# A change to a kernel

A Trainium2 kernel in raw Bass. Each change is traced through the code before it is run; then its result is given, and at the end why.

## The inputs

From the reference program:

~~~python
D_MODEL = 1024
BATCH = 1
SEQ = 256
DEPTH = 2
N_META = 16
EPS = 1e-6
SSD_D_INNER = 2 * D_MODEL
SSD_HEAD_DIM = 64
SSD_HEADS = SSD_D_INNER // SSD_HEAD_DIM
SSD_GROUPS = 8
SSD_HPG = SSD_HEADS // SSD_GROUPS
SSD_STATE = 128
SSD_CONV = 4
SSD_CHUNK = 128
SSD_CONV_DIM = SSD_D_INNER + 2 * SSD_GROUPS * SSD_STATE
SSD_IN_DIM = SSD_D_INNER + SSD_CONV_DIM + SSD_HEADS
MLA_HEADS = 16
MLA_NOPE = 64
MLA_ROPE = 32
MLA_V = 64
MLA_QK = MLA_NOPE + MLA_ROPE
MLA_Q_RANK = 384
MLA_KV_RANK = 256
MLA_IN_DIM = MLA_Q_RANK + MLA_KV_RANK + MLA_ROPE
ROPE_THETA = 10000.0
ATTN_BLOCK = 128
D_FF = 4 * D_MODEL
N_SSD_LAYERS = (DEPTH + 1) // 2
N_MLA_LAYERS = DEPTH // 2
N_MEM = 256
RMS_EPS = 1e-6
N_SUBNORMS = 6
ML_HEADS = 4
ML_QK_DIM = D_MODEL // 2 // ML_HEADS
ML_V_DIM = D_MODEL // ML_HEADS
ML_CHUNK = 64
ML_GATE_CAP = 15.0
ML_IN_WIDTH = 2 * ML_HEADS * ML_QK_DIM + 2 * D_MODEL + 2 * ML_HEADS
SB_HEADS = 16
SB_HEAD_DIM = D_MODEL // SB_HEADS
SB_BLOCK = 128
XA_HEADS = 4
def setup_inputs(seed=0):
    out = dict(first_inputs(seed))
    for name, value in second_inputs(seed + 1).items():
        if name != "x":
            out[name + "_2"] = value
    return out
def setup_inputs(seed=0):
    import zlib
    import numpy as np
    out = dict(_drawn_inputs(seed))
    spreads = {}
    factors = {'ssd_norm': 2.672,
     'mla_q_a_norm': 8.0,
     'mla_kv_a_norm': 8.0,
     'mla_q_norm': 8.0,
     'mla_k_norm': 8.0,
     'mem_norm_gain_2': 28.159,
     'ml_head_gain_2': 51.136,
     'norm_gains_2': 4.818}
    for name, (base, spread) in spreads.items():
        noise = np.random.default_rng([zlib.crc32(name.encode()), seed]).standard_normal(out[name].shape)
        drawn = base * np.exp(spread * noise) if base else spread * noise
        out[name] = __import__('jax').numpy.asarray(drawn.astype(out[name].dtype))
    for name, factor in factors.items():
        out[name] = (out[name] * factor).astype(out[name].dtype)
    return out
~~~

## The kernel

This version passes the check below. Parts that the changes do not touch are left out, as marked.

~~~python
from contextlib import ExitStack
import concourse.bass as bass
from concourse import mybir
ALU = mybir.AluOpType
ACT = mybir.ActivationFunctionType
AX = mybir.AxisListType
F32 = mybir.dt.float32
F32R = mybir.dt.float32r
T1 = 272
T2 = 256
NMETA = 16
TILES = [(0, 16), (16, 128), (144, 128)]
LATENT = (3, 4, 5, 0, 1, 2)
QUART = [(0, 6), (6, 6), (12, 5), (17, 5)]
LOGS = "natural_log_exp_and_others"
EXPS = "exp_and_others"
# ... lines 17 to 23 stand in the diff
               ("qan", 3), ("kvan", 2), ("qn", 1), ("kn", 1), ("kn1", 1), ("memn", 8), ("ng", 96), ("gatb", 1),
               ("hg", 8)]:
    COLS[_n] = (_at, _w)
    _at += _w
NCOL = _at
NFIRST = COLS["ntge"][0]
KC = {
    "dt": 8, "ssd": 8, "ssdo": 8, "up0": 8, "down0": 8, "up1": 8, "down1": 8,
# ... lines 32 to 40 left out
def make_plan():
    p = [("dt", 0, 0)]
    p += [("ssd", 0, m) for m in range(48)]
    p += [("ssdo", r, m) for r in range(2) for m in range(8)]
# ... lines 45 to 69 left out
PLAN = make_plan()
AT = {b: i for i, b in enumerate(PLAN)}
MEMBANK = {("xkv0", 8): 3, ("xkv0", 9): 4, ("xkv0", 10): 5, ("xkv0", 11): 6, ("xkv0", 12): 3, ("xkv0", 13): 4,
         ("xkv1", 8): 3, ("xkv1", 9): 4, ("xkv1", 14): 3, ("xkv1", 15): 4}
NORMS = {"mix0": ("lnmix", 0, 0, T1), "mlp0": ("lnmlp", 0, 0, T1), "mla": ("lnmix", 1, 0, T1),
         "mlp1": ("lnmlp", 1, NMETA, T2), "ml": ("ng", 0, NMETA, T2), "xa0": ("ng", 2, NMETA, T2),
         "ffn0": ("ng", 4, NMETA, T2), "sb": ("ng", 6, NMETA, T2), "xa1": ("ng", 8, NMETA, T2),
# ... lines 77 to 92 left out
    def then_inc(self, sem, n):
        return self
class Queue:
    def __init__(self, eng):
        self.eng, self.seen, self.i, self.fed, self.tab, self.root = eng, {}, 0, 0, "", None
    def wait_ge(self, sem, n):
        if self.eng is None:
            return
        assert n >= 1, sem.name
        if self.seen.get(sem.name, 0) < n:
            self.seen[sem.name] = n
            self.eng.wait_ge(sem, n)
# ... lines 105 to 109 left out
    def matmul(self, o, l, r, start, stop, skip=False):
        return self.eng.matmul(o, l, r, start=start, stop=stop, skip_group_check=skip) if self.eng else Nothing()
    def transpose(self, o, i, ident):
        return self.eng.transpose(o, i, ident) if self.eng else Nothing()
    def activation(self, o, i, f, scale=1.0, bias=0.0, accum=None):
        if self.eng is None:
            return Nothing()
        if accum is None:
            return self.eng.activation(o, i, f, bias=bias, scale=scale)
        return self.eng.activation(o, i, f, bias=bias, scale=scale, accum_out=accum)
# ... lines 120 to 124 left out
    def tt(self, o, a, b, op):
        return self.eng.tensor_tensor(o, a, b, op) if self.eng else Nothing()
# ... lines 127 to 144 left out
    def mset(self, o, v):
        return self.eng.memset(o, v) if self.eng else Nothing()
# ... lines 147 to 152 left out
def build_program(nc, cpack, xin, memin, W, out):
    with ExitStack() as ctx:
        def sb(name, shape, dt=F32):
            return ctx.enter_context(nc.sbuf_tensor(name, shape, dt))
# ... lines 157 to 159 left out
        def sig(name):
            sigs.append(Sig(sem(name)))
            return sigs[-1]
        cp = sb("cp", [128, NCOL])
        def cc(name, i=0, w=None, p0=0, p1=128):
            a, full = COLS[name]
            return cp[p0:p1, a + i:a + i + (full - i if w is None else w)]
        X = sb("X", [128, 8, T1])
        HNH = sb("HNH", [128, 8, T1], F32R)
        HNL = sb("HNL", [128, 8, T1], F32R)
        ASH = sb("ASH", [128, 16, T1], F32R)
        ASL = sb("ASL", [128, 16, T1], F32R)
        RAW = sb("RAW", [128, NRAW, 1024])
        WH = sb("WH", [128, NWS, 1024], F32R)
        WL = sb("WL", [128, NWS, 1024], F32R)
        SCR = sb("SCR", [128, 16128])
        Rbuf = sb("Rbuf", [128, 6, T1])
        SQ = sb("SQ", [128, 8, T1])
        TMP = sb("TMP", [128, 8, T1])
        MX2 = sb("MX2", [128, 16])
        RM = sb("RM", [128, T2])
        banks = [ctx.enter_context(nc.psum_tensor(f"pb{i}", [128, 512], F32)) for i in range(8)]
# ... lines 182 to 204 left out
        use = sig("block_done")
# ... lines 206 to 212 left out
        def act_split(q, i):
            while q.fed < min(i + LEAD + 1, len(PLAN)):
                j = q.fed
                q.fed += 1
                n = KC[PLAN[j][0]] * 128
                q.wait_ge(s_raw[j % NRAW], 16 * (j // NRAW + 1))
                if j >= NWS:
                    q.wait_ge(*use[j - NWS])
                q.activation(WH[:, j % NWS, 0:n], RAW[:, j % NRAW, 0:n], ACT.Copy).then_inc(*hi(j))
        def dve_split(q, i):
            while q.fed < min(i + LEAD_LO + 1, len(PLAN)):
                j = q.fed
                q.fed += 1
                n = KC[PLAN[j][0]] * 128
                q.wait_ge(*hi[j])
                q.tt(WL[:, j % NWS, 0:n], RAW[:, j % NRAW, 0:n], WH[:, j % NWS, 0:n].bitcast(F32),
                     ALU.subtract).then_inc(*lo(j))
        def load(q, j):
            name, r, m = PLAN[j]
            if j >= NRAW:
                q.wait_ge(*lo[j - NRAW])
            q.dma(RAW[:, j % NRAW, 0:KC[name] * 128], W[name][r, m]).then_inc(s_raw[j % NRAW], 16)
        def bank_of(i):
# ... lines 236 to 242 stand in the diff
            return (eva if act else evd)[i]
        def pe_bank_free(q, i):
            name, r, m = PLAN[i]
            if name == "wqb":
# ... lines 247 to 249 left out
                else:
                    q.wait_ge(*eva[AT["wk", 0, 7]])
            elif name == "mlao" and m < 3:
                q.wait_ge(*qsq[7])
# ... lines 254 to 261 stand in the diff
            elif i > AT["mlin", 0, 23]:
                q.wait_ge(*evicted(max(j for j in range(i - 12, i) if bank_of(j) is bank_of(i))))
            elif i >= 3:
                q.wait_ge(*evicted(i - 3))
# ... lines 266 to 270 left out
        def pe_chunks(q, i, T, xs, k0, k1):
            o = bank_of(i)[:, 0:T]
            kc = KC[PLAN[i][0]]
# ... lines 274 to 283 left out
        def act_block(q, name, r, m, T):
            i = q.block(name, r, m)
            act_split(q, i)
            return i, bank_of(i)[:, 0:T]
        def dve_block(q, name, r, m, T):
            i = q.block(name, r, m)
            dve_split(q, i)
            return i, bank_of(i)[:, 0:T]
# ... lines 292 to 329 left out
        def pool_pair(q, key, c, T):
            if c % 2 and c < 6:
                q.wait_ge(*square[key, c])
                q.tt(SQ[:, c - 1, 0:T], SQ[:, c - 1, 0:T], SQ[:, c, 0:T], ALU.add).then_inc(*pair(key, c // 2))
        def pool_chain(q, key, c, T):
            if 0 < c < CHAINED[key]:
# ... lines 336 to 338 left out
                q.tt(SQ[:, 0, 0:T], SQ[:, 0, 0:T], SQ[:, c, 0:T], ALU.add).then_inc(*added(key, c))
# ... lines 340 to 342 left out
        def act_table(q, key, r, T, D, free=None, eps=None):
# ... lines 344 to 347 left out
            q.activation(r, SUMS[0:r.shape[0], 0:T], ACT.Ln, 1.0 / D,
                         cc("eps", 0, 1, 0, r.shape[0]) if eps is None else eps).then_inc(*lnr(key))
            q.wait_ge(*lnr[key])
            q.activation(r, r, ACT.Exp, -0.5).then_inc(*rough(key))
        def dve_newton(q, key, r, ss, D, ready, eps=1e-6):
# ... lines 353 to 357 left out
            q.stt(w, ss, eps * D, r, ALU.add, ALU.mult).then_inc(*nw(key, 0))
# ... lines 359 to 361 left out
            q.stt(r, w, 1.5, r, ALU.add, ALU.mult).then_inc(*rms(key))
        def act_norm(q, key, c, ready, free, d=None):
# ... lines 364 to 368 left out
            q.activation(HNH[:, c, 0:T] if d is None else d, x, ACT.Copy, cc(gname, gi * 8 + c, 1)).then_inc(*high(key, c))
            act_square(q, key, c, x, T, ready)
        def dve_norm(q, key, c, h=None, d=None):
            gname, gi, t0, T = NORMS[key]
            if h is None:
# ... lines 374 to 376 left out
        def act_part(q, tag, c, dst, src, free, *ready, scale=1.0):
# ... lines 378 to 381 left out
            q.activation(dst, src, ACT.Copy, scale).then_inc(*ah(tag, c))
# ... lines 383 to 397 left out
        xdd = carve(2, 256)
        btk = carve(2, 128)
        EE = carve(2, 512)
# ... lines 401 to 408 stand in the diff
        dtd, dta = sig("dt_dve"), sig("dt_act")
        dtp = sig("dt_pe")
        ident, tap, tanh, silu = sig("conv_base"), sig("conv_tap"), sig("tanh"), sig("silu")
        prep_b, prep_a = sig("prep_b"), sig("prep_a")
        cbd, xdtd, xddd, btkd = sig("cb_masked"), sig("xdt"), sig("xdd"), sig("bt")
        cex, cem = sig("c_decay"), sig("c_scaled")
        rel, dexp, weighed = sig("decay_relu"), sig("decay_exp"), sig("weighed")
        yps, sps = sig("y_ps"), sig("state_ps")
        sta0, stv, sta1 = sig("state0"), sig("state1_decayed"), sig("state1")
        ytake, gated, vrow = sig("y_taken"), sig("y_gated"), sig("y_normed")
        def ssd_channel(n):
# ... lines 420 to 425 stand in the diff
            return evd[1 + n] if n < FIRST else use[1 + n]
# ... lines 427 to 433 stand in the diff
            return o, L, (3 * g + i) % 2
        def before(g, i, n):
            p = 3 * g + i - n
# ... lines 437 to 451 left out
        def pe_prepare(q, g, i):
# ... lines 453 to 456 left out
            if p is None:
                q.wait_ge(*dtd["to_end", 1])
                q.wait_ge(*dta["dec"])
            else:
                q.wait_ge(*(btkd[p] if p[1] < 2 else xdtd[p]))
            q.wait_ge(*silu[6 * g + 3])
            q.matmul(b[0:L, 0:L], G[:, 2, o:o + L], G[:, 3, o:o + L], True, True)
            q.transpose(b[0:L, 128:256], G[:, 0, o:o + L], cc("ident"))
            t = q.transpose(b[0:L, 256:384], G[:, 1, o:o + L], cc("ident"))
            if i < 2:
                t = q.transpose(b[0:L, 384:512], G[:, 2, o:o + L], cc("ident"))
# ... lines 468 to 481 stand in the diff
                q.wait_ge(*ytake[p])
            q.wait_ge(*weighed[g, i])
            q.wait_ge(*xdtd[g, i])
            if i:
                q.wait_ge(*(sta0[g] if i == 1 else sta1[g]))
                q.wait_ge(*cem[g, i])
            for h in range(4):
                o_ = yb[64 * (h % 2):64 * (h % 2) + 64, 128 * (h // 2):128 * (h // 2) + L]
                t = q.matmul(o_, xdt[0:L, z, 64 * h:64 * h + 64], E4[0:L, h, 0:L], True, i == 0)
                if i:
                    t = q.matmul(o_, STA[:, i - 1, 64 * h:64 * h + 64], CE[:, 128 * h:128 * h + 128], False, True)
            t.then_inc(*yps(g, i))
            if i < 2:
                if i:
                    q.wait_ge(*sta0[g])
                elif g:
                    q.wait_ge(*sta1[g - 1])
                q.wait_ge(*btkd[g, i])
                q.wait_ge(*xddd[g, i])
                q.matmul(sbk[:, 0:256], btk[:, i, :], xdd[:, i, :], True, True).then_inc(*sps(g, i))
# ... lines 502 to 507 left out
        def pe_ssd_core(q, g, k):
# ... lines 509 to 519 left out
            elif k == 11:
                pe_group_sums(q, ("ssd", g), g % 2, T1, rms["ssd", g - 1] if g else rms["mix0"])
        def pe_ssd(q):
# ... lines 523 to 531 left out
            for n in range(48):
                pe_block(q, "ssd", 0, n, T1, raw if n < FIRST else xs)
# ... lines 534 to 537 left out
            ax = as_chunks("ssd", 0, 16, T1)
            for m in range(8):
                for g, k in ssd_cores(48 + m):
                    pe_ssd_core(q, g, k)
                pe_block(q, "ssdo", 0, m, T1, ax[0:8])
            begun = []
# ... lines 544 to 557 stand in the diff
                pe_feed(q, "mlp0", m, T1, rms["ssd", 7])
        def act_dt(q):
            d = [dtT[0:32, k, :] for k in range(6)]
            q.activation(aex[0:32, :], cc("alog", 0, 1, 0, 32), ACT.Exp).then_inc(*dta("a"))
            q.wait_ge(*evd[0])
            q.activation(d[1], d[0], ACT.Abs, 1.0, cc("dtb", 0, 1, 0, 32)).then_inc(*dta("abs"))
# ... lines 564 to 567 left out
            q.activation(d[5], d[0], ACT.Relu, 1.0, cc("dtb", 0, 1, 0, 32)).then_inc(*dta("relu"))
# ... lines 569 to 572 left out
        def act_dt_core(q, k):
            b = banks[3]
            q.wait_ge(*dtp[k])
            if k == 0:
                for i, (o, L) in enumerate(TILES):
# ... lines 578 to 584 stand in the diff
                for i, (o, L) in enumerate(TILES):
                    q.activation(acs[0:L, i, :], b[0:L, 64 * i:64 * i + 32], ACT.Copy).then_inc(*dta("acs", i))
                q.activation(dec[:, :], b[:, 96:128], ACT.Exp).then_inc(*dta("dec"))
                for i in range(2):
# ... lines 589 to 594 stand in the diff
            E4 = EE[:, z, :].rearrange("p (h l) -> p h l", h=4)
            A4 = a[:, :].rearrange("p (h l) -> p h l", h=4)
            if i < 2:
                q.wait_ge(*xdtd[g, i])
# ... lines 599 to 602 left out
                q.activation(btk[0:L, i, :], b[0:L, 384:512], ACT.Copy).then_inc(*btkd(g, i))
            q.wait_ge(*prep_a[g, i])
# ... lines 605 to 610 left out
            if p is not None:
# ... lines 612 to 614 left out
            t.then_inc(*rel(g, i))
            q.wait_ge(*rel[g, i])
            q.activation(E4[0:L, :, 0:L], E4[0:L, :, 0:L], ACT.Exp, -1.0).then_inc(*dexp(g, i))
        def act_ssd_core(q, g, k):
            s = g % 2
            key = ("ssd", g)
            if k == 1:
                act_prepare(q, g, 0)
            elif k == 2:
                act_prepare(q, g, 1)
            elif k == 3:
                q.wait_ge(*sps[g, 0])
# ... lines 627 to 636 stand in the diff
            elif k == 11:
                act_table(q, key, row(RG0 + s, T1), T1, 256, vrow[g - 2, 1] if g > 1 else None)
            elif k == 13:
                for c in range(2):
                    act_part(q, "ssd", 2 * g + c, ASH[:, 2 * g + c, 0:T1], TMP[:, 6 + c, 0:T1],
                             use[AT["ssd", 0, FIRST - 1]], vrow[g, c], scale=cc("ssdn", 2 * g + c, 1))
        def act_ssd_item(q, n):
            if n >= 2:
                q.wait_ge(*silu[n - 2])
# ... lines 646 to 653 left out
        def act_normed(q, c):
            q.wait_ge(*xn[c])
            q.activation(HNH[:, c, 0:T1], SQ[:, c, 0:T1], ACT.Copy, cc("lnmix", c, 1)).then_inc(*nh(c))
        def act_ssd(q):
# ... lines 658 to 661 left out
            act_split(q, -LEAD)
# ... lines 663 to 665 left out
            for n in range(48):
                act_block(q, "ssd", 0, n, T1)
                if n % 6 < 4:
                    ch = ssd_channel(n)
                    q.wait_ge(*halved["b"])
                    q.wait_ge(*ssd_ready(n))
                    if n >= 3:
                        q.wait_ge(*silu[n - 3])
                    q.activation(TMP[:, n % 3, 0:T1], ssd_source(n), ACT.Identity, cc("convw", 96 + ch, 1),
                                 cc("convb", ch, 1)).then_inc(*ident(n))
# ... lines 676 to 682 left out
                if n in (1, 3):
                    act_dt_core(q, n // 2)
            act_ssd_item(q, 47)
            for m in range(8):
# ... lines 687 to 693 stand in the diff
            for m in range(8):
                i, b = act_block(q, "ssdo", 1, m, T1)
                act_norm(q, "mlp0", m, evd[i], use[AT["ssd", 0, 47]])
        def dve_dt(q, b):
# ... lines 698 to 702 left out
            q.stt(d[4], d[3], -1.0, d[1], ALU.add, ALU.subtract).then_inc(*dtd("error"))
            q.wait_ge(*dta["ln"])
            q.tt(d[5], d[5], d[2], ALU.add).then_inc(*dtd("softplus"))
# ... lines 706 to 714 left out
        def dve_dt_core(q, k):
            b = banks[3]
            if k == 0:
                q.wait_ge(*dtd["adt"])
                for i, (o, L) in enumerate(TILES):
                    q.scan(dtT[0:32, 3, o:o + L], cc("ones", 0, L, 0, 32), dtT[0:32, 5, o:o + L], 0.0, ALU.mult,
                           ALU.add).then_inc(*acd("scanned", i))
            else:
# ... lines 723 to 728 left out
                q.wait_ge(*aca["high"])
                q.tt(ACS[32:64, :], dtT[0:32, 3, :], ACS[0:32, :].bitcast(F32), ALU.subtract).then_inc(*acd("low"))
        def dve_prepare(q, g, i):
# ... lines 732 to 735 left out
            if p is not None:
# ... lines 737 to 739 left out
            if p is not None:
# ... lines 741 to 743 left out
            q.tt(xd, b[0:L, 128:384].rearrange("p (h d) -> p h d", h=4), bl(dtk[0:L, i, 4 * g:4 * g + 4], 64),
                 ALU.mult).then_inc(*xdtd(g, i))
            if i < 2:
                q.wait_ge(*xdtd[g, i])
# ... lines 748 to 760 left out
        def dve_take(q, g, i):
            o, L, z = ssd_tile(g, i)
            G, y = G6[:, g % 3], YB[:, g % 2]
            if i == 1:
                q.wait_ge(*sta0[g])
                q.wait_ge(*dta["dec"])
                if g:
                    q.wait_ge(*yps[g - 1, 2])
                q.tt(STA[:, 1, :].rearrange("p (h d) -> p h d", h=4), STA[:, 0, :].rearrange("p (h d) -> p h d", h=4),
# ... lines 770 to 776 stand in the diff
                q.wait_ge(*vrow[g - 2, 1])
            for c in range(2):
                t = q.stt(y[:, c, o:o + L], G[:, c, o:o + L], cc("ssdd", 2 * g + c, 1),
                          banks[5][:, 128 * c:128 * c + L], ALU.mult, ALU.add)
            t.then_inc(*ytake(g, i))
        def dve_ssd_core(q, g, k):
            s = g % 2
            key = ("ssd", g)
# ... lines 785 to 794 left out
                dve_prepare(q, g, 2)
                dve_take(q, g, 1)
            elif k == 6:
# ... lines 798 to 814 stand in the diff
                          ASH[:, 2 * g + c, 0:T1].bitcast(F32), ALU.mult, ALU.subtract).then_inc(*al("ssd", 2 * g + c))
        def dve_silu(q, n):
            q.wait_ge(*tanh[n])
# ... lines 818 to 820 left out
            q.stt(G6[:, n // 6 % 3, n % 6, :], TMP[:, 3 + n % 2, 0:T1], 1.0, v, ALU.add, ALU.mult).then_inc(*silu(n))
        def dve_taps(q, n):
            if n % 6 < 4:
                q.wait_ge(*ident[n])
                for k in range(3):
# ... lines 826 to 828 left out
                    q.stt(v, ssd_source(n)[:, 0:T1 - 3 + k], cc("convw", 32 * k + ssd_channel(n), 1), v, ALU.mult,
                          ALU.add).then_inc(*tap(n, k))
# ... lines 831 to 838 left out
        def dve_x(q, name, r, m, ready):
# ... lines 840 to 843 left out
            q.tt(X[:, m, 0:T1], X[:, m, 0:T1], b, ALU.add).then_inc(*evd(i))
        def dve_ssd(q):
            for c in range(8):
                dve_norm(q, "mix0", c, ASH[:, 8 + c, 0:T1], ASL[:, 8 + c, 0:T1])
            dve_split(q, -LEAD_LO)
            dve_newton(q, "mix0", row(RST, T1), SUMS[:, 0:T1], 1024, rough["mix0"])
            i, b = dve_block(q, "dt", 0, 0, T1)
            dve_split(q, 3 - LEAD_LO)
            dve_dt(q, b)
            for n in range(48):
                i, b = dve_block(q, "ssd", 0, n, T1)
                if n < FIRST:
                    q.wait_ge(*use[i])
                    if n >= 2:
                        q.wait_ge(*ssd_read(n - 2))
# ... lines 859 to 873 left out
            dve_silu(q, 46)
            dve_silu(q, 47)
            for m in range(8):
                for g, k in ssd_cores(48 + m):
# ... lines 878 to 884 stand in the diff
                dve_x(q, "ssdo", 1, m, evd[AT["ssdo", 0, m]])
                if m:
                    dve_norm(q, "mlp0", m - 1)
        def pool_ssd(q):
# ... lines 889 to 894 stand in the diff
                for g, k in ssd_cores(n):
                    if k in (2, 5):
                        i = 1 if k == 2 else 2
# ... lines 898 to 903 stand in the diff
        r2 = sig("r_squared")
        sqr = sig("relu_squared")
        xadd = sig("x_added")
        MT = (T1, T2)
        def up_free(l, q4):
            if q4 > 1:
                return use[AT[f"down{l}", q4 - 2, 7]]
            return use[AT["ssdo", 1, 7]] if l == 0 else use[AT["mlao", 0, 7]]
        def mlp_order():
            return [("up", 0), ("up", 1), ("down", 0), ("up", 2), ("down", 1), ("up", 3), ("down", 2), ("down", 3)]
        def pe_mlp(q, l, nxt):
            key = f"mlp{l}"
            xs = hn_chunks(key)
            for kind, q4 in mlp_order():
                for m in range(8):
                    if kind == "up":
                        pe_block(q, f"up{l}", 0, 8 * q4 + m, MT[l], xs)
                        if q4 == 0 and m == 0:
                            pe_rest(q, key, MT[l], al["o", 7] if l else rms["ssd", 7])
# ... lines 923 to 926 left out
        def act_mlp(q, l, nxt):
            key, T = f"mlp{l}", MT[l]
            for kind, q4 in mlp_order():
                if kind == "down" and q4 == 3:
                    q.table(LOGS)
                for m in range(8):
                    if kind == "up":
                        n, c = 8 * q4 + m, q4 % 2 * 8 + m
                        i, b = act_block(q, f"up{l}", 0, n, T)
                        if n == 0:
                            act_table(q, key, row(RST, T), T, 1024,
                                      evd[AT["ssd", 0, FIRST - 1]] if l == 0 else evd[AT["mlain", 0, 2]])
# ... lines 939 to 975 left out
        def pool_mlp(q, l, nxt):
            T, t0 = MT[l], T1 - MT[l]
            for kind, q4 in mlp_order():
                for m in range(8):
# ... lines 980 to 984 left out
                    else:
# ... lines 986 to 989 left out
                        else:
                            q.wait_ge(*evd[AT["ssdo", 1, m] if l == 0 else AT["mlao", 0, m]])
                        q.tt(X[:, m, t0:T1], X[:, m, t0:T1], TMP[:, 6 + n % 2, 0:T], ALU.add).then_inc(*xadd(l, q4, m))
# ... lines 993 to 1124 left out
        def pe_key_root(q, h):
            if h:
                q.wait_ge(*kw[h - 1])
            else:
                q.wait_ge(*eva[AT["wk", 0, 7]])
                q.wait_ge(*rkd["low"])
            q.matmul(banks[2][:, 0:T1], RSEL[:, h:h + 1].broadcast_to([128, 128]), RKP[:, :], True, True).then_inc(*bk(h))
# ... lines 1132 to 1290 left out
        def act_transposed(q, p):
# ... lines 1292 to 1294 left out
            q.activation(PT1[:, p % 2, :], banks[5][:, :], ACT.Copy).then_inc(*pt1(p))
        def act_transposed_rest(q, p):
# ... lines 1297 to 1301 left out
            q.activation(PT2[0:32, p % 2, 256:512], banks[6][0:32, 256:512], ACT.Copy).then_inc(*pt2(p))
# ... lines 1303 to 1310 left out
        def act_mla(q):
            q.table(LOGS)
            q.activation(IDR[:, :], cc("ident"), ACT.Copy).then_inc(*maskr("ident"))
            q.activation(CMR[:, :], cc("cmask"), ACT.Copy).then_inc(*maskr("mask"))
            q.activation(RSEL[:, :], cc("rsel"), ACT.Copy).then_inc(*maskr("selectors"))
# ... lines 1316 to 1346 left out
            q.activation(RKP[0:16, :], RK[0:16, 1, :], ACT.Copy).then_inc(*rka("high"))
# ... lines 1348 to 1387 left out
        def dve_rope_keys(q, k):
            v = TMP[64:96, 0, 0:T1]
            w = TMP[64:128, 1, 0:T1]
            if k == 0:
                q.wait_ge(*rms["kv"])
                q.stt(w, SUMS[64:128, 0:T1], 256 * 1e-6, row(RKV, T1)[64:128, :], ALU.add, ALU.mult).then_inc(*kpe("inverse"))
# ... lines 1394 to 1399 left out
            elif k == 2:
                q.wait_ge(*kpe["cos"])
                q.wait_ge(*rcs["kv"])
                q.tt(kpr[64:96, 1, :], kpr[64:96, 0, :], v, ALU.add).then_inc(*kpe("turned"))
# ... lines 1404 to 1466 left out
        def dve_mla(q):
# ... lines 1468 to 1505 left out
            q.tt(RK[0:16, 1, :], RK[0:16, 1, :], banks[5][0:16, 16:16 + T1], ALU.add).then_inc(*rkd("ss"))
# ... lines 1507 to 1514 left out
            q.tt(RKP[32:48, :], RK[0:16, 1, :], RKP[0:16, :].bitcast(F32), ALU.subtract).then_inc(*rkd("low"))
# ... lines 1516 to 1546 left out
            for m in range(8):
# ... lines 1548 to 1550 left out
                q.tt(X[:, m, NMETA:T1], X[:, m, NMETA:T1], b, ALU.add).then_inc(*evd(i))
# ... lines 1552 to 1555 left out
        def pool_mla(q):
            q.mset(RKP[:, :].bitcast(F32), 0.0).then_inc(*rkz(0))
            q.mset(vmt, 0.0).then_inc(*cleared("vmt"))
            q.mset(PT2[:, :, 256:512], 0.0).then_inc(*cleared("PT2"))
# ... lines 1560 to 1648 left out
        def act_fill_end(q, kind, l, m):
            if kind == "k":
# ... lines 1651 to 1654 left out
                q.activation(KM[:, m, :], bank_of(i)[:, 0:T2], ACT.Copy).then_inc(*eva(i))
# ... lines 1656 to 1660 left out
            for t in range(2):
                q.activation(VM[:, t, 256 * m:256 * m + 256], bank_of(i + t)[:, 0:256], ACT.Copy).then_inc(*eva(i + t))
# ... lines 1663 to 1744 left out
        def dve_post_norm(q, post):
# ... lines 1746 to 1750 left out
            def add(m):
                if m % 2 == 0:
# ... lines 1753 to 1755 left out
                    q.tt(d, d, Y[:, m, :], ALU.add).then_inc(*xpd(post, m))
# ... lines 1757 to 1771 left out
        def pool_post_norm(q, post):
            for m in (1, 3, 5, 7):
# ... lines 1774 to 1776 left out
                q.tt(d, d, Y[:, m, :], ALU.add).then_inc(*xpp(post, m))
# ... lines 1778 to 1955 left out
        def dve_gate_core(q, k):
            g = [gt[0:4, i, :] for i in range(6)]
            one = cc("onerow", 0, 256, 0, 4)
            if k == 0:
                q.wait_ge(*evd[AT["gate", 0, 0]])
                q.ts(gt[0:64, 0, :], gt[0:64, 0, :], cc("gatb", 0, 1, 0, 64), ALU.add).then_inc(*gd("biased"))
# ... lines 1962 to 1968 left out
            elif k == 2:
# ... lines 1970 to 1972 left out
                q.scan(g[3], one, g[1], 0.0, ALU.mult, ALU.add).then_inc(*gd("b"))
# ... lines 1974 to 1979 left out
                q.tt(g[5], g[3], g[4], ALU.add).then_inc(*gd("bm"))
# ... lines 1981 to 2017 left out
        def dve_mlstm(q):
# ... lines 2019 to 2025 left out
            for n in range(24):
# ... lines 2027 to 2035 left out
                elif j > 3:
# ... lines 2037 to 2042 left out
                    q.ts(SO[:, s, j - 4, :], TMP[:, 2 + j % 2, 0:T2], 0.5, ALU.mult, 0.5, ALU.add).then_inc(*so(h, j))
# ... lines 2044 to 2059 left out
        def pool_mlstm(q):
# ... lines 2061 to 2071 left out
            q.mset(gt[:, 4:6, :], 0.0).then_inc(*gzero(0))
# ... lines 2073 to 2153 left out
        def act_xa_core(q, l, h, k):
# ... lines 2155 to 2163 left out
            elif k == 1:
# ... lines 2165 to 2167 left out
                q.activation(PX[:, s].rearrange("p j q -> p (j q)"), banks[5][:, :], ACT.Copy).then_inc(*xp(l, h))
# ... lines 2169 to 2298 left out
        def dve_ffn(q, l):
# ... lines 2300 to 2304 left out
            for kind, q4 in ffn_order():
                c0, n = QUART[q4]
                if kind == "up":
                    for j in range(n):
# ... lines 2309 to 2321 left out
                        q.stt(v, TMP[:, 3 + x % 2, 0:T2], 1.0, v, ALU.add, ALU.mult).then_inc(*gsil(l, x))
# ... lines 2323 to 2328 left out
                else:
                    for m in range(8):
# ... lines 2331 to 2340 left out
                        if q4 == 3 and m == 7:
                            q.wait_ge(*evd[i])
                            q.wait_ge(*yadd[l, 2, 7])
                            q.tt(Y[:, 7, :], Y[:, 7, :], TMP[:, 6 + x % 2, 0:T2], ALU.add).then_inc(*ylast(l))
# ... lines 2345 to 2347 left out
        def pool_ffn(q, l):
            post = f"fd{l}"
            for q4 in (1, 2, 3):
                for m in range(8 if q4 < 3 else 7):
# ... lines 2352 to 2355 left out
                    q.tt(Y[:, m, :], Y[:, m, :], TMP[:, 6 + x % 2, 0:T2], ALU.add).then_inc(*yadd(l, q4, m))
# ... lines 2357 to 2371 left out
        def pe_sb_core(q, c, k):
# ... lines 2373 to 2396 left out
            else:
                if c:
                    q.wait_ge(*al["sb", c - 1])
# ... lines 2400 to 2459 left out
        def dve_sb_core(q, c, k):
            s = c % 2
            if k == 0:
# ... lines 2463 to 2466 left out
                for e in range(2):
                    L = Ls[:, s, e, :]
                    q.wait_ge(*ll[c, e])
                    q.stt(L, banks[3 + e][:, 0:384], 0.0, L, ALU.max, ALU.add).then_inc(*lsp(c, e))
            elif k == 2:
                for e in range(2):
# ... lines 2473 to 2475 left out
                    q.tt(Ws[:, s, e, :], banks[3 + e][:, 0:384], cc("n384"), ALU.add).then_inc(*zd(c, e))
            else:
                dve_part(q, "sb", c, ASL[:, c, 0:T2], banks[6][:, 0:T2], ASH[:, c, 0:T2])
        def dve_sb(q):
            R = row(RST, T2)
            dve_norm(q, "sb", 7)
            for n in range(24):
# ... lines 2483 to 2485 left out
                if n == 0:
                    dve_newton(q, "sb", R, SUMS[:, 0:T2], 1024, rough["sb"])
                    q.wait_ge(*rms["sb"])
# ... lines 2489 to 2601 left out
def kernel(**inputs):
# ... lines 2603 to 2632 left out
    arr["wqb"] = lay(np.concatenate([wq, wq[:, :, 80:96], wq[:, :, 64:80]], 2).reshape(384, 2048), 1, 3)
# ... lines 2634 to 2638 left out
    gw = np.zeros((1024, 128), np.float32)
# ... lines 2640 to 2646 left out
    arr["mlin"] = lay(np.concatenate(cols, 1), 1, 8)
# ... lines 2648 to 2654 left out
    for l in range(2):
# ... lines 2656 to 2658 left out
        arr[f"xkv{l}"] = np.concatenate([lay(kv[:, 0:1024], 1, 8), vv], 1)
# ... lines 2660 to 2665 left out
    C = np.zeros((128, NCOL), np.float32)
    def put(name, a, i=0, p0=0):
        c = COLS[name][0] + i
        C[p0:p0 + a.shape[0], c:c + a.shape[1]] = a
    def colm(v):
        return v.reshape(-1, 128).T
    j = np.arange(128)
    put("eps", np.full((128, 1), 1e-6, np.float32))
    put("one", np.ones((128, 1), np.float32))
    put("ident", np.eye(128, dtype=np.float32))
    le = (j[:, None] <= j[None, :]).astype(np.float32)
    lt = (j[:, None] < j[None, :]).astype(np.float32)
    put("tri", le)
    put("ntge", -(j[:, None] >= j[None, :]).astype(np.float32))
    put("nones", -np.ones((128, 128), np.float32))
    put("ones", np.ones((128, 128), np.float32))
    one = np.ones((128, 128), np.float32)
    put("m384", np.concatenate([le, one, le], 1))
    put("s384", np.concatenate([lt, one, lt], 1))
    neg = np.where(lt > 0, 0.0, -1e30).astype(np.float32)
    put("n384", np.concatenate([neg, 0 * one, neg], 1))
    put("cmask", np.where(j[None, :] <= j[:, None], 0.0, -1e30).astype(np.float32))
    sel = np.zeros((128, 142), np.float32)
    sel[0:64, 14] = 1.0
    sel[64:128, 15] = 1.0
    put("sel2", sel)
    bdm = np.zeros((128, 128), np.float32)
    bdm[0:16, 0:64] = 1.0
    bdm[16:32, 64:128] = 1.0
    put("bdm", bdm)
    rsel = np.zeros((128, 16), np.float32)
    rsel[0:16] = np.eye(16)
    rsel[32:48] = np.eye(16)
    put("rsel", rsel)
    put("i384", np.full((128, 1), 1.0 / 384, np.float32))
    put("i256", np.full((128, 1), 1.0 / 256, np.float32))
    inv = (1.0 / (np.float32(10000.0) ** (np.arange(0, 32, 2, dtype=np.float32) / np.float32(32)))).astype(np.float32)
    ang = (np.arange(T1, dtype=np.float32)[:, None] * inv[None, :]).astype(np.float32)
    put("cs", np.concatenate([np.ones((64, T1), np.float32), np.cos(ang).T, np.cos(ang).T, -np.sin(ang).T,
                              np.sin(ang).T], 0))
    put("onerow", np.ones((128, 256), np.float32))
    for l in range(2):
        put("lnmix", colm(f["ln_mix"][l]), 8 * l)
        put("lnmlp", colm(f["ln_mlp"][l]), 8 * l)
        for i in range(6):
            put("ng", colm(f["norm_gains_2"][l, i]), 8 * (6 * l + i))
    for k in range(4):
# ... lines 2713 to 2719 stand in the diff
    put("ssdd", np.broadcast_to(d[:, 1][None, :], (64, 16)), 0, 64)
    put("ssdn", colm(f["ssd_norm"][0]))
    put("qan", colm(f["mla_q_a_norm"][0]))
    put("kvan", colm(f["mla_kv_a_norm"][0]))
    swap = list(range(96)) + list(range(80, 96)) + list(range(64, 80))
    put("qn", f["mla_q_norm"][0][swap][:, None])
    put("kn", f["mla_k_norm"][0][swap][:, None])
    put("kn1", np.concatenate([f["mla_k_norm"][0][0:64], np.ones(64, np.float32)])[:, None])
    put("memn", colm(f["mem_norm_gain_2"]))
    put("gatb", f["ml_b_gate_2"][0][0:4, None])
    put("gatb", f["ml_b_gate_2"][0][4:8, None], 0, 32)
    put("hg", colm(f["ml_head_gain_2"][0]))
    def feat(a):
        return np.ascontiguousarray(a.T.reshape(8, 128, a.shape[0]).transpose(1, 0, 2))
    x_all = feat(np.concatenate([f["meta_tokens"], f["x"][0]], 0))
# ... lines 2735 to 2739 left out
    ap = {n: nc.dram_tensor(n, list(a.shape), mybir.dt.float32, kind="ExternalInput").ap() for n, a in arrays.items()}
    out = nc.dram_tensor("out_0", [128, 8, T2], mybir.dt.float32, kind="ExternalOutput").ap()
# ... lines 2742 to 2746 left out
~~~

## The check

Each version is built for the chip and then run in the instruction-level simulator with its race detector on. The run must end, and the outputs must be finite and agree with the reference within bounds. A version can fail by a data race, a semaphore race, a deadlock, NaN or inf, wrong values, a read of memory that it has not written, or a refusal by the build. The simulator fills memory that was never written with NaN and refuses most reads of bytes that still belong to an earlier tile. The race detector takes semaphore waits and drains, with what follows from them, as order. Queue order serves between TensorE's matmuls and transposes, except in the row-tile case below; on another engine it does not order a compute instruction's write after an earlier compute instruction's read, whatever the distance. It also counts as data races, when nothing orders them, two engines on one PSUM bank and 32-partition quadrant, reads included; two matmuls from different row tiles of one tiling mode into one bank and quadrant; and two Pool instructions in which different Q7 cores both read or both write the same 16 partitions, the cores being counted from each operand's start partition. A wait on an engine's compute instruction covers its earlier compute instructions. Most reads of SBUF or PSUM bytes last written under another tensor's name are refused, padding included.

## Change 1, to the kernel above

~~~diff
--- before.py
+++ after.py
@@ -17,7 +17,7 @@
 COLS = {}
 _at = 0
 for _n, _w in [("eps", 1), ("one", 1), ("lnmix", 16), ("ones", 128), ("ident", 128), ("tri", 128), ("convw", 128),
-               ("convb", 32), ("dtb", 1), ("dsel", 32), ("alog", 1), ("ssdd", 16), ("ssdn", 16), ("lnmlp", 16),
+               ("convb", 32), ("dtb", 1), ("dsel", 12), ("alog", 1), ("ssdd", 16), ("ssdn", 16), ("lnmlp", 16),
                ("ntge", 128), ("nones", 128),
                ("m384", 384), ("s384", 384), ("n384", 384), ("cmask", 128), ("sel2", 142), ("bdm", 128),
                ("i384", 1), ("i256", 1), ("rsel", 16), ("cs", 272), ("onerow", 256),
@@ -236,7 +236,16 @@
             name, r, m = PLAN[i]
             if name == "wqb":
                 return banks[m // 2 % 2]
+            if name == "ssd" and m >= FIRST:
+                return banks[TURN[m % 4]]
+            if name == "ssdo":
+                return banks[TURN[m % 4] if r == 0 or m < 4 else OUTS[m - 4]]
             return banks[3 if name == "mlao" and m == 3 else MEMBANK.get((name, m), i % 3)]
+        def block_read(i):
+            name, r, m = PLAN[i]
+            return ssd_read(m) if name == "ssd" and m >= FIRST else evicted(i)
+        def bank_user(i):
+            return max(j for j in range(max(0, i - 12), i) if bank_of(j) is bank_of(i))
         def evicted(i):
             name, r, m = PLAN[i]
             act = name in ("up0", "up1", "wk", "xkv0", "xkv1") or name == "mlin" and m % 6 in (2, 3)
@@ -254,8 +263,12 @@
                 q.wait_ge(*kw[15])
             elif name == "mlao" and m == 3:
                 q.wait_ge(*ex[14])
-            elif AT["ssd", 0, FIRST] <= i - 3 <= AT["ssd", 0, 47]:
-                q.wait_ge(*ssd_read(i - 4))
+            elif (name, r, m) == ("ssd", 0, SIXTH):
+                pass
+            elif (name, r) == ("ssdo", 1) and m in (4, 5):
+                q.wait_ge(*(xdtd[7, 2] if m == 4 else rel[7, 2]))
+            elif AT["ssd", 0, FIRST] <= i <= AT["up0", 0, 2]:
+                q.wait_ge(*block_read(bank_user(i)))
             elif (name, m) in MEMBANK:
                 for w in v_free(name, m):
                     q.wait_ge(*w)
@@ -401,8 +414,10 @@
         CE = carve(512)
         STA = carve(2, 256)
         ACS = sb("ACS", [64, T1], F32R)
-        DSEL = sb("DSEL", [64, 32], F32R)
+        DSEL = sb("DSEL", [128, 8], F32R)
+        HROW = sb("HROW", [128, 4, T1], F32R)
         halved = sig("conv_halved")
+        hclear = sig("head_rows_cleared")
         spare = sig("spare_state_rows")
         xn, nh, nl = sig("x_normed"), sig("xn_high"), sig("xn_low")
         acd, aca = sig("decay_rows_dve"), sig("decay_rows_act")
@@ -420,6 +435,9 @@
             g, j = divmod(n, 6)
             return 2 * g + j if j < 2 else (16 + g if j == 2 else 24 + g)
         FIRST = 6
+        SIXTH = 7
+        TURN = (0, 1, 2, 6)
+        OUTS = (3, 4, 0, 1)
         def ssd_source(n):
             return U[:, n % 2, :] if n < FIRST else bank_of(1 + n)[:, 0:T1]
         def ssd_ready(n):
@@ -427,7 +445,7 @@
         def ssd_read(n):
             return tap[n, 2] if n % 6 < 4 else silu[n]
         def ssd_cores(n):
-            c = [(g, n - 6 * g - 5) for g in range(8) if 1 <= n - 6 * g - 5 <= 13]
+            c = [(g, n - 6 * g - 5) for g in range(8) if 1 <= n - 6 * g - 5 <= 14]
             return c[::-1] if n < 48 else c
         def ssd_tile(g, i):
             o, L = TILES[i]
@@ -468,14 +486,13 @@
             t.then_inc(*prep_b(g, i))
             if p is not None:
                 q.wait_ge(*rel[p])
-            q.wait_ge(*acd["low"])
-            for h in range(4):
-                t = q.matmul(a[:, 128 * h:128 * h + L], DSEL[:, 4 * g + h:4 * g + h + 1].broadcast_to([64, 128]),
-                             ACS[:, o:o + L], True, True)
-            t.then_inc(*prep_a(g, i))
+            q.wait_ge(*aca["rows"])
+            q.wait_ge(*hclear[0])
+            q.matmul(a[:, :].rearrange("p (h l) -> p h l", h=4)[:, :, 0:L], DSEL[:, g:g + 1].broadcast_to([128, 128]),
+                     HROW[:, :, o:o + L], True, True).then_inc(*prep_a(g, i))
         def pe_apply(q, g, i):
             o, L, z = ssd_tile(g, i)
-            yb, sbk = banks[5], banks[6]
+            yb, sbk = banks[5], banks[5][:, 256:512]
             E4 = EE[:, z, :].rearrange("p (h l) -> p h l", h=4)
             p = before(g, i, 1)
             if p is not None:
@@ -544,14 +561,14 @@
             for n in range(56, 61):
                 for g, k in ssd_cores(n):
                     pe_ssd_core(q, g, k)
-                if n < 59:
+                if n < 60:
                     i = q.block("ssdo", 1, n - 56)
                     pe_bank_free(q, i)
                     q.wait_ge(*lo[i])
                     pe_chunks(q, i, T1, ax[8:16], 0, 6)
                     begun.append(i)
             for m in range(8):
-                if m < 3:
+                if m < 4:
                     pe_chunks(q, begun[m], T1, ax[8:16], 6, 8)
                 else:
                     pe_block(q, "ssdo", 1, m, T1, ax[8:16])
@@ -578,7 +595,7 @@
                     q.activation(adk[0:L, i, :], b[0:L, 64 * i + 32:64 * i + 64], ACT.Copy)
                     t = q.activation(dtk[0:L, i, :], b[0:L, 64 * i:64 * i + 32], ACT.Copy)
                 t.then_inc(*dta("tok"))
-                q.activation(DSEL[:, :], cc("dsel", 0, 32, 0, 64), ACT.Copy).then_inc(*aca("selectors"))
+                q.activation(DSEL[:, :], cc("dsel", 0, 8), ACT.Copy).then_inc(*aca("selectors"))
                 q.wait_ge(*acd["scanned", 2])
                 q.activation(ACS[0:32, :], dtT[0:32, 3, :], ACT.Copy).then_inc(*aca("high"))
             else:
@@ -589,6 +606,10 @@
                     L = TILES[i][1]
                     q.wait_ge(*dtd["to_end", i])
                     q.activation(dte[0:L, i, :], dte[0:L, i, :], ACT.Exp).then_inc(*dta("dte", i))
+                q.wait_ge(*acd["low"])
+                for h in range(4):
+                    t = q.activation(HROW[0:64, h, :], ACS[:, :].bitcast(F32), ACT.Copy, cc("dsel", 8 + h, 1, 0, 64))
+                t.then_inc(*aca("rows"))
         def act_prepare(q, g, i):
             o, L, z = ssd_tile(g, i)
             b, a = banks[3], banks[4]
@@ -627,10 +648,10 @@
                 if g:
                     q.wait_ge(*yps[g - 1, 1])
                     q.wait_ge(*stv[g - 1])
-                q.activation(STA[:, 0, :], banks[6][:, 0:256], ACT.Copy).then_inc(*sta0(g))
+                q.activation(STA[:, 0, :], banks[5][:, 256:512], ACT.Copy).then_inc(*sta0(g))
             elif k == 5:
                 act_prepare(q, g, 2)
-            elif k == 9:
+            elif k == 10:
                 for c in range(2):
                     q.wait_ge(*gated[g])
                     q.activation(SQ[:, 2 * s + c, 0:T1], YB[:, s, c, :], ACT.Square).then_inc(*square(key, c))
@@ -687,7 +708,7 @@
                 for g, k in ssd_cores(48 + m):
                     act_ssd_core(q, g, k)
                 act_block(q, "ssdo", 0, m, T1)
-            for n in range(56, 61):
+            for n in range(56, 62):
                 for g, k in ssd_cores(n):
                     act_ssd_core(q, g, k)
             q.table(LOGS)
@@ -770,7 +791,7 @@
                      bl(dec[:, 4 * g:4 * g + 4], 64), ALU.mult).then_inc(*stv(g))
                 q.wait_ge(*stv[g])
                 q.wait_ge(*sps[g, 1])
-                q.tt(STA[:, 1, :], STA[:, 1, :], banks[6][:, 0:256], ALU.add).then_inc(*sta1(g))
+                q.tt(STA[:, 1, :], STA[:, 1, :], banks[5][:, 256:512], ALU.add).then_inc(*sta1(g))
             q.wait_ge(*yps[g, i])
             q.wait_ge(*silu[6 * g + 1])
             if g > 1:
@@ -798,17 +819,18 @@
                 dve_weigh(q, g, 2)
             elif k == 8:
                 dve_take(q, g, 2)
+            elif k == 9:
                 q.wait_ge(*ytake[g, 2])
                 q.wait_ge(*silu[6 * g + 5])
                 q.stt(y[:, :, :], y[:, :, :], 0.5, G6[:, g % 3, 4:6, :], ALU.mult, ALU.mult).then_inc(*gated(g))
-            elif k == 12:
+            elif k == 13:
                 dve_newton(q, key, row(RG0 + s, T1), SUMS[:, 0:T1], 256, rough[key])
-            elif k == 13:
                 q.wait_ge(*rms[key])
                 if g:
                     q.wait_ge(*al["ssd", 2 * g - 1])
                 for c in range(2):
                     q.tt(TMP[:, 6 + c, 0:T1], y[:, c, :], row(RG0 + s, T1), ALU.mult).then_inc(*vrow(g, c))
+            elif k == 14:
                 for c in range(2):
                     q.wait_ge(*ah["ssd", 2 * g + c])
                     q.stt(ASL[:, 2 * g + c, 0:T1], TMP[:, 6 + c, 0:T1], cc("ssdn", 2 * g + c, 1),
@@ -878,7 +900,7 @@
                     dve_ssd_core(q, g, k)
                 dve_x(q, "ssdo", 0, m, (s_x[m // 2], 16))
             dve_split(q, AT["ssdo", 0, 7] + 1)
-            for n in range(56, 61):
+            for n in range(56, 62):
                 for g, k in ssd_cores(n):
                     dve_ssd_core(q, g, k)
             for m in range(8):
@@ -889,6 +911,9 @@
             q.wait_ge(s_cp[0], 16)
             q.ts(cc("convw"), cc("convw"), 0.5, ALU.mult).then_inc(*halved("w"))
             q.ts(cc("convb"), cc("convb"), 0.5, ALU.mult).then_inc(*halved("b"))
+            q.wait_ge(*halved["b"])
+            q.mset(HROW[64:128, :, :].bitcast(F32), 0.0).then_inc(*hclear(0))
+            q.wait_ge(*hclear[0])
             q.mset(btk[:, 0, :], 0.0).then_inc(*spare("btk"))
             q.mset(xdd[:, 0, :], 0.0).then_inc(*spare("xdd"))
             for n in range(61):
@@ -898,6 +923,8 @@
                         o, L = TILES[i]
                         C4 = CE[:, :].rearrange("p (h l) -> p h l", h=4)
                         q.wait_ge(*cex[g, i])
+                        if i == 1:
+                            q.wait_ge(*silu[6 * g + 6 if g < 7 else 47])
                         q.tt(C4, C4, bc(G6[:, g % 3, 3, o:o + L], 4), ALU.mult).then_inc(*cem(g, i))
             for m in range(8):
                 pool_chain(q, "mlp0", m, T1)
@@ -2713,7 +2740,9 @@
         put("convw", colm(f["ssd_conv_w"][0, k]), 32 * k)
     put("convb", colm(f["ssd_conv_b"][0]))
     put("dtb", f["ssd_dt_bias"][0][:, None])
-    put("dsel", np.concatenate([np.eye(32, dtype=np.float32)] * 2, 0))
+    head = np.arange(64) % 32
+    put("dsel", (head[:, None] // 4 == np.arange(8)[None, :]).astype(np.float32))
+    put("dsel", (head[:, None] % 4 == np.arange(4)[None, :]).astype(np.float32), 8)
     put("alog", f["ssd_a_log"][0][:, None])
     d = f["ssd_d"][0].reshape(16, 2)
     put("ssdd", np.broadcast_to(d[:, 0][None, :], (64, 16)), 0, 0)
~~~

### Trace

1. The hunks, in order.
- `dsel` shrinks from 32 to 12 columns of `cp`.
- `bank_of` gives ssd blocks m>=6 and ssdo blocks `TURN=(0,1,2,6)`, and the last four ssdo blocks `OUTS=(3,4,0,1)`. `block_read` and `bank_user` are new.
- `pe_bank_free` gets new branches.
- `DSEL` becomes [128,8]; `HROW` [128,4,272] F32R and `hclear` are new.
- `ssd_cores` runs to k=14.
- `pe_prepare` uses one matmul into bank 4 instead of four.
- The state sum moves from bank 6 to `banks[5][:, 256:512]` in PE, ACT and DVE.
- PE opens four ssdo r=1 blocks early instead of three.
- ACT fills `DSEL` and `HROW[0:64]`.
- Squares move to k=10, gating to k=9, newton and `vrow` to k=13, and the low part to k=14. ACT and DVE loop to 62.
- Pool clears `HROW[64:128]` and waits on a silu before `cem[g,1]`. The host packs the new `dsel`.

2. Is the single matmul right? `DSEL[k,g]` is 1 for (k%32)//4==g, and `HROW[k,h,:]` is `ACS[k]` times (k%32)%4==h. The product picks head 4g+h, its high row plus its low row, as before. Columns are 4×128=512, one bank, or 4×16=64. Rows 64..127 of `DSEL` are zeros from `C = np.zeros`. Rows 64..127 of `HROW` are cleared by Pool, and `hclear[0]` is waited. `aca["rows"]` follows "selectors" and "high" on ACT, so it covers `DSEL`. ACT waits `acd["low"]` before reading `ACS`. This closes.

3. Pool memset cores: the memset starts at partition 64, so its cores differ from those of an instruction starting at 0. A wait on `halved["b"]` stands before it and one on `hclear[0]` after it. Both sides close.

4. Space: `HROW` adds 4352 B, `DSEL` saves 96 and `cp` 80, so growth is 4176 B. `NRAW` and `NWS` are left out, so the total cannot be formed.

5. Block banks. ssd 6 (i=7) takes bank 2 and waits on i=5. ssd 7 takes bank 6, no longer used for state, with no wait among the block users. ssd 8 takes bank 0 after i=6, and ssd 10 takes bank 2 after `tap[6,2]`. A tap waits `ident`, so ACT's read is covered; for n%6>=4, `silu` covers `tanh`. The last trips: ssdo r=1 m=3 takes bank 6 after ssdo r=0 m=7. m=4 takes bank 3 after `xdtd[7,2]`, and m=5 takes bank 4 after `rel[7,2]`. m=6 takes bank 0 after i=57. up0 0, 1, 2 (i=65, 66, 67) take banks 2, 0, 1 after i=59, 63, 64. up0 3 waits `evicted(65)`, bank 2. These close.

6. Core moves. `gated` at k=9 precedes the squares at k=10, the sums at k=11 and newton at k=13. `vrow[g]` waits `al["ssd", 2g-1]`, issued at n=6g+13, before n=6g+18. For g=7, k=14 falls at n=61, inside `range(56, 62)`. PE needs no k above 11, so its 61 bound is enough.

7. Pool's `silu[6g+6]` wait: block 6g+6 is issued before PE's later applies, and for g=7 `silu[47]` is issued before the n=48 cores. The exact DVE loop lines are left out; no printed wait closes a cycle.

8. Four early blocks: PE at n=59 waits `lo[60]`. DVE has run `dve_split(q, AT["ssdo", 0, 7] + 1)`, that is to 57+`LEAD_LO`, before its tail cores. If `LEAD_LO` were 2, `lo[60]` would come only with block 58, after DVE waits `use[57]`, whose last chunks PE issues after the n=59 wait. `NWS`=3 would also hold slot 57. Both constants are left out, so this stays a possible deadlock, not a finding.

9. Bank 5 now holds y in columns 0:256 and state in 256:512, on all quadrants. Three engines touch it. For i=1, PE's y matmuls wait `sta0[g]` and `ytake[g,0]`. `take(g,1)` waits `sps[g,1]` before `yps`, so PE's last write is covered. For i=2 there is no state matmul. Those close.

10. For i=0, PE issues the y matmuls with `yps(g,0)`, then `q.matmul(sbk[:, 0:256], btk[:, i, :], xdd[:, i, :], ...)` with `sps(g,0)`. Its waits are `sta1[g-1]`, `btkd[g,0]` and `xddd[g,0]`. DVE's `dve_take(q,g,0)` waits `yps[g,0]`, `silu[6g+1]` and `vrow[g-2,1]`, then reads `banks[5][:, 128*c:...]`. None of these is after `sps(g,0)`, and the matmul does not wait for `ytake[g,0]`. The Trainium skill's page on PSUM says two engines on one bank and quadrant collide even at disjoint columns.

11. ACT's `sta0(g)` copy waits `sps[g,0]`, `yps[g-1,1]` and `stv[g-1]`, then reads bank 5. It does not wait `ytake[g,0]`, and the i=0 take does not wait `sta0[g]`. Read against read counts too. With the old bank 6 neither pair shared a bank.

12. Could other waits order them? The k at which DVE runs the i=0 take is in lines left out. If it were k=4 and after the taps of that n, `ident[n]` would imply a later PE block and an ACT step past `sta0`, covering g<7. For g=7 (n=51) no taps remain. `use` of ssdo r=0 m=2 could cover PE. DVE's waits on `hi` cover ACT's `sta0(7)` from n=50 only if ACT issued that split after it, and ACT's splits run ahead by `LEAD`. No printed line supplies the ACT-to-DVE edge.

13. Ranking: the bank 5 sharing at i=0 comes first, as early as group 0 if the core placement does not help, and at group 7 by the missing `sta0` edge. The deadlock at block 60 would come later and depends on constants not printed. The forecast is a PSUM bank race between the i=0 take and the state sum or its ACT copy, with doubt left by the omitted core schedule.

Verdict before the run: it fails with a data race (chance of passing: 36 in 100).

### Result

The version failed with a data race.

~~~text
PsumBankConflict: PSUM bank conflict (core 0): DVE READ(pb5) and the earlier PE WRITE(pb5) both use PSUM bank 5, partitions 0-31, and nothing orders them: the earlier instruction is PE instruction #275 and engine DVE is only synchronized with PE instructions through #274.
Prior Instruction I-1430 :  PE Matmult wait:S[xdd]>=1 out=[dt.float32@pb5_set+256:[[512, 128], [1, 256]]] in=[dt.float32@SCR_set+9313:[[16128, 128], [1, 256]], dt.float32@SCR_set+9825:[[16128, 128], [1, 128]]] start_tensor_calc=True stop_tensor_calc=True tile_size=(128, 128) tile_position=(0, 0)  update:S[state_ps]++1
Current Instruction I-19031 : DVE TensorScalarPtr wait:S[silu]>=2 out=[dt.float32@SCR_set+5440:[[16128, 128], [1, 16]]] in=[dt.float32@SCR_set+544:[[16128, 128], [1, 16]], dt.float32@cp_set+576:[[3097, 128], [1, 1]], dt.float32@pb5_set:[[512, 128], [1, 16]]] op0=AluOpType.mult reverse0=False op1=AluOpType.add reverse1=False apply_transpose=False is_tensor_scalar_addr=False is_scalar_tensor_tensor=True is_tensor_tensor_scan=False negate_second_output=False 
~~~

## Trying a fix

Steps 10 and 11 found it: PE's #275 is the `sps(0,0)` matmul into columns 256 onward; the DVE read is `dve_take(q,0,0)`, covered only through #274, `yps(0,0)`. Waiting for `sta0[g]` orders that take after PE's write and ACT's read in every group.

~~~diff
--- before.py
+++ after.py
@@ -783,6 +783,6 @@
             o, L, z = ssd_tile(g, i)
             G, y = G6[:, g % 3], YB[:, g % 2]
+            q.wait_ge(*sta0[g])
             if i == 1:
-                q.wait_ge(*sta0[g])
                 q.wait_ge(*dta["dec"])
                 if g:
~~~

`sta0(g)` waits for `sps[g,0]`, so one wait closes both bank 5 pairs, and no printed wait of `sta0(g)` needs `ytake[g,0]`. Later takes already follow it. The left-out place of the i=0 take could still matter if it precedes `dve_prepare(q,g,1)`. The larger risk is step 8's possible deadlock at `lo[60]`, which this first fault may hide; the constants are not printed. A pass is likelier than not. Chance of passing: 71 in 100.

The patched version deadlocked.

~~~text
DeadlockException: Deadlock detected!
simulate(): machine quiescent with 43 timeline(s) still parked — deadlock:
  core 0 I-16008: parked on SemWait { wait: SyncWait { sync_type: semaphore, id: 115, ant_name: Some("evicted_dve"), wait_mode: sem_ge_imm, wait_value: Some(16), wait_reg: None }, receive_overhead_ns: 8 }
  core 0 I-16009: parked on DeviceAcquire { device: Engine { engine: Activation, component: WAIT_STAGE }, role: OTHER, parts: DeviceParts { mask: 65535, mode: 0 } }
  core 0 I-16011: parked on DeviceAcquire { device: Engine { engine: Activation, component: WAIT_STAGE }, role: OTHER, parts: DeviceParts { mask: 65535, mode: 0 } }
  core 0 I-183: parked on SemWait { wait: SyncWait { sync_type: semaphore, id: 113, ant_name: Some("w_low"), wait_mode: sem_ge_imm, wait_value: Some(61), wait_reg: None }, receive_overhead_ns: 0 }
[cut]
~~~

### A second try, on top of the first

The bank 5 conflict is gone; step 8's deadlock, which it hid, now shows. `w_low` at 61 is `lo[60]`, which PE awaits at n=59 because the change opens a fourth block. `evicted_dve` at 16 counts `dt`, six early `ssd` blocks, eight of `ssdo` r=0, then block 57, so ACT stands in `act_norm` after `act_block` of 57. DVE's split at 57 likely reaches 59 (`LEAD_LO` 2); `lo[60]` comes with block 58, after `use[57]`, whose last chunks PE holds behind `lo[60]`. The message is cut before any DVE line. DVE must split block 60 before awaiting `use[57]`. Before its tail cores would be too early if `hi[60]` comes only with ACT's block 57, after ACT's tail; hence directly after DVE's tail.

~~~diff
--- before.py
+++ after.py
@@ -904,4 +904,5 @@
                 for g, k in ssd_cores(n):
                     dve_ssd_core(q, g, k)
+            dve_split(q, AT["ssdo", 1, 0] + 1)
             for m in range(8):
                 dve_x(q, "ssdo", 1, m, evd[AT["ssdo", 0, m]])
~~~

DVE then makes `lo[60]` from `hi[60]`, which ACT issues by block 57 if `LEAD` is at least 3; DVE's earlier split to 59 needed `hi[59]` from block 56, which implies that. ACT is parked past its slot waits, so `use[60 - NWS]` held. The tail cores need nothing of PE after n=58. The remaining risk is a later fault in the new bank turns or the up0 handover, so a pass is likely but not sure. Chance of passing: 82 in 100.

The patched version passed the check.

The passing run confirms both repairs together: the `sta0[g]` wait orders the i=0 take, and the added split supplies `lo[60]`. They cure both faults, though the patched version was not run on a chip. That `LEAD_LO` is 2 is inferred: its line is left out, and the deadlock message is cut before any DVE line. The i=0 take now waits for ACT's state copy, since the two reads of bank 5 must be ordered one way or the other, and the fourth block's early chunks wait for DVE's tail.

## Why change 1 failed

The deciding rule is that order between engines is needed per bank and 32-partition quadrant, disjoint columns included; it comes from the Trainium skill's page on PSUM. Before the change, bank 6 kept the state sum apart from y, and with three blocks opened early `lo[59]` was the last that PE awaited there.

The second rule is that a wait placed ahead of a block's last chunks may not need anything its partner issues only after that block.

A chip would be exposed to the first fault too: the page reports `PSUM_COLLISION` and wrong read data when such accesses overlap.

The trace in hindsight. The forecast of the trace was right, by the real cause. Step 10 decided it, and step 13 allowed "as early as group 0", which the message confirms.

Step 12 rested on left-out lines. Its conditional cover for g<7 did not exist for the reported group 0 pair. No run reported step 11's ACT copy pair on its own; the wait for `sta0[g]` orders that pair as well.

Step 8 named the second fault before any run but left it open because the constants are not printed. The first try's run showed it, and step 13 had ranked it rightly as the later one. The patched version passes with the four early blocks kept. Steps 4 and 7 left a total and the loop lines open. Step 1 errs in one detail: `vrow` does not move, as it stood at k=13 before the change.

To carry over. When a PSUM result moves into free columns of a bank that another result uses, check that every two accesses of that bank and quadrant by different engines are ordered, reads against reads included, and not only each reader against the matmul that produced its own columns. When one engine starts one more block early, check that the engine preparing that block's operands reaches it without waiting for a block whose last chunks the first engine issues only after that early start.
